# A change to a kernel

A Trainium2 kernel in Tile for eight cores. Each change is traced through the code before it is run; then its result is given, and at the end why.

## The inputs

From the reference program:

~~~python
D_MODEL = 1024
BATCH = 1
SEQ = 256
DEPTH = 2
N_MIXERS = 2
HEAD_DIM = 64
MIX_WIDTH = D_MODEL
MEM_HEADS = 4
MEM_WIDTH = MEM_HEADS * HEAD_DIM
TOK_WIDTH = MIX_WIDTH - MEM_WIDTH
MEM_LEN = 256
S5_GROUP_CH = 16
S5_GROUPS = TOK_WIDTH // S5_GROUP_CH
S5_STATE = 64
DT_MIN = 0.001
DT_MAX = 0.1
MOBA_HEADS = TOK_WIDTH // HEAD_DIM
MOBA_BLOCK = 256
MOBA_TOPK = 3
Q_CHUNK = 32
FFN_HIDDEN = -(-(8 * D_MODEL) // (3 * 256)) * 256
N_S5_LAYERS = (DEPTH + 1) // 2
N_MOBA_LAYERS = DEPTH // 2
RMS_EPS = 1e-6
NEG_INF = -1e30
kernel_name = "hybrid_s5_moba_memory_trunk"
~~~

The reference program's inputs, by name, type and shape, before any split over the cores:

~~~text
x: bfloat16 [1, 256, 1024]
mem: bfloat16 [1, 256, 1024]
mem_norm_g: bfloat16 [1024]
w_mem_kv: bfloat16 [1024, 512]
mix_norm_g: bfloat16 [2, 1024]
s5_w_in: bfloat16 [1, 1024, 1024]
s5_lambda_re: bfloat16 [1, 48, 64]
s5_lambda_im: bfloat16 [1, 48, 64]
s5_log_dt: bfloat16 [1, 48]
s5_b_re: bfloat16 [1, 48, 64, 16]
s5_b_im: bfloat16 [1, 48, 64, 16]
s5_c_re: bfloat16 [1, 48, 16, 64]
s5_c_im: bfloat16 [1, 48, 16, 64]
s5_d: bfloat16 [1, 768]
s5_w_glu: bfloat16 [1, 768, 768]
s5_b_glu: bfloat16 [1, 768]
moba_w_in: bfloat16 [1, 1024, 2560]
w_out: bfloat16 [2, 1024, 1024]
ffn_norm_g: bfloat16 [2, 1024]
w_gate: bfloat16 [2, 1024, 2816]
w_up: bfloat16 [2, 1024, 2816]
w_down: bfloat16 [2, 2816, 1024]
final_norm_g: bfloat16 [1024]
~~~

## The kernel

This version passes the check below. Parts that the changes do not touch are left out, as marked.

~~~python
import numpy as np
import concourse.bass as bass
import concourse.tile as tile
from concourse import mybir
from concourse.masks import make_identity
BF = mybir.dt.bfloat16
F16 = mybir.dt.float16
F32 = mybir.dt.float32
ALU = mybir.AluOpType
ACTF = mybir.ActivationFunctionType
AX = mybir.AxisListType
ET = mybir.EngineType
ALL = ("core_a", "core_b", "hbm")
GROUPS = [list(range(8))]
EPS = 1e-6
MAGIC = 12582912.0
TWO_PI = 6.283185307179586
# ... lines 18 to 23 stand in the diff
        "s5_b_re": (None, ALL, None, None),
        "s5_b_im": (None, ALL, None, None),
        "s5_c_re": (None, ALL, None, None),
        "s5_c_im": (None, ALL, None, None),
        "s5_d": (None, ALL),
        "s5_w_glu": (None, None, ALL),
# ... lines 30 to 57 left out
def kernel(tc, ins, outs):
    nc = tc.nc
    V, A, P, T, S = nc.vector, nc.scalar, nc.gpsimd, nc.tensor, nc.sync
    out = outs[0]
    core_tab = nc.inline_tensor(_core_table(), name="core_tab")
    lane_tab = nc.inline_tensor(_lane_table(), name="lane_tab")
    x = ins["x"][0]
    mem = ins["mem"][0]
    def after(dma, ins_):
        if ins_ is not None:
            tc.add_manual_dep(dma.ins, ins_.ins.name, mybir.DependencyInfo(mybir.DependencyClass.Sync, mybir.DependencyReason.DATA), reason="load pacing")
        return dma
# ... lines 70 to 74 left out
    ):
        def sb(shape, dt, name):
            return sp.tile(shape, dt, name=name)
        def rot(shape, dt, tag, bufs=2):
            return rp.tile(shape, dt, name=tag, tag=tag, bufs=bufs)
        def ps_mm(shape, name, dt=F32):
            return pp.tile(shape, dt, name=name, tag="mm", bufs=4)
        def ps_tp(shape, name, dt=BF):
            return pp.tile(shape, dt, name=name, tag="tp", bufs=3)
        def ps_sm(shape, name, dt=F32):
# ... lines 85 to 97 stand in the diff
        bglu = sb([96, 1], BF, "bglu")
        gfr = sb([4, 256], BF, "gfr")
        win = wp.tile([128, 8, 160], BF, name="win")
        wkv = wp.tile([128, 8, 96], BF, name="wkv")
        wglu = wp.tile([96, 8, 96], BF, name="wglu")
        wo = [wp.tile([128, 8, 128], BF, name=f"wo{l}") for l in range(2)]
        wgu = [wp.tile([128, 8, 2, 352], BF, name=f"wgu{l}") for l in range(2)]
        wd = [wp.tile([128, 3, 1024], BF, name=f"wd{l}") for l in range(2)]
        ctab = wp.tile([128, 202], F32, name="ctab")
# ... lines 107 to 179 stand in the diff
        P.iota(ntab[:, 0:4], [[-1, 4]], base=3, channel_multiplier=0, allow_small_or_imprecise_dtypes=True)
        P.iota(ntab[:, 4:9], [[1, 5]], base=0, channel_multiplier=0, allow_small_or_imprecise_dtypes=True)
        P.iota(ntab[:, 9:73], [[4, 64]], base=0, channel_multiplier=0, allow_small_or_imprecise_dtypes=True)
        gm = wp.tile([128, 2], F32, name="gm")
# ... lines 184 to 188 left out
        mhalf = wp.tile([128, 2], F32, name="mhalf")
# ... lines 190 to 195 left out
        for ri in range(2):
# ... lines 197 to 199 left out
        sel4 = wp.tile([4, 128], BF, name="sel4")
        V.tensor_copy(sel4[:].rearrange("p (b q) -> p b q", b=4), ident[0:4, 0:4].unsqueeze(2).to_broadcast([4, 4, 32]))
        identh = wp.tile([128, 128], F16, name="identh")
        V.tensor_copy(identh[:], ident[:])
        nident = wp.tile([128, 128], F16, name="nident")
        V.tensor_scalar_mul(nident[:], ident[:], -1.0)
        identf = wp.tile([128, 128], F32, name="identf")
# ... lines 207 to 212 stand in the diff
        ag_s = [[sb([128, 8, 1], F32, f"ag_s{l}{h}") for h in range(2)] for l in range(3)]
# ... lines 214 to 220 stand in the diff
        ):
            sem_of = {id(t): s for t, s in zip(recvs, cc_.sems)}
            def gather(dst, src):
                s = sem_of[id(dst)]
                inc = cc_.remote_dma_broadcast_einops(dst[:], src, remote_sem=s, repeat="R p f -> S p R f")
                cc_.wait_inc(s, inc, acquire=[dst[:]])
            def alltoall(dst, src, pat, **kw):
                s = sem_of[id(dst)]
                inc = cc_.remote_dma_broadcast_einops(dst[:], src, remote_sem=s, rearrange=pat, **kw)
                cc_.wait_inc(s, inc, acquire=[dst[:]])
            def rstd_from(ss, r):
# ... lines 232 to 263 stand in the diff
            V.tensor_copy(lam[:].rearrange("p a b -> p (a b)"), rT[:])
            ld = sb([128, 2, 3], F32, "ld")
            V.tensor_tensor(ld[:], lam[:], dt[:].unsqueeze(1).to_broadcast([128, 2, 3]), op=ALU.mult)
            mag = sb([128, 3, 9], F32, "mag")
            V.tensor_tensor(mag[:], ld[:, 0, :].unsqueeze(2).to_broadcast([128, 3, 9]),
                            ntab[:, 0:9].unsqueeze(1).to_broadcast([128, 3, 9]), op=ALU.mult)
            A.activation(mag[:].rearrange("p a b -> p (a b)"), mag[:].rearrange("p a b -> p (a b)"), ACTF.Exp)
# ... lines 271 to 293 stand in the diff
            P.memset(m4[:, :, :, 0:1], 0.0)
            bd = sb([128, 2, 3, 32], BF, "bd")
            P.tensor_tensor(bd[:].rearrange("p r a (g c) -> p (r a) g c", g=2),
                            bc[:].rearrange("p r a c -> p (r a) c").unsqueeze(2).to_broadcast([128, 6, 2, 16]),
                            gm[:].unsqueeze(1).unsqueeze(3).to_broadcast([128, 6, 2, 16]), op=ALU.mult)
# ... lines 299 to 301 left out
            P.tensor_tensor(dsum[:], den[:, 0], den[:, 1], op=ALU.add)
            pw = sb([128, 2, 3, 9], F32, "pw")
            V.tensor_tensor(pw[:], tr[:], mag[:].unsqueeze(1).to_broadcast([128, 2, 3, 9]), op=ALU.mult)
            w1p = {}
            pairs = {"ir": (1, 0), "rr": (0, 0), "ii": (1, 1), "ri": (0, 1)}
# ... lines 307 to 324 stand in the diff
                wps = ps_mm([128, 3, 128], f"w1ps{ri}")
                for q in range(3):
                    T.matmul(wps[:, q], w1p[a][:, q].rearrange("p j c -> p (j c)"), identh[:], start=True, stop=False)
                    T.matmul(wps[:, q], w1p[b][:, q].rearrange("p j c -> p (j c)"), idn[:], start=False, stop=True)
                A.copy(w1[ri][:].rearrange("p a n -> p (a n)"), wps[:].rearrange("p a n -> p (a n)"))
            make_w1(0)
            make_w1(1)
            V.tensor_copy(cc[:, :, 1, :], cc[:, :, 0, :])
# ... lines 333 to 345 stand in the diff
            P.tensor_tensor(fq[:], nm[:], lp[:, 1:2].to_broadcast([128, 2, 3]), op=ALU.mult)
            ff = sb([128, 2, 3], F32, "ff")
            P.tensor_tensor(ff[:, 0], fp[:, 0], fq[:, 1], op=ALU.add)
            P.tensor_tensor(ff[:, 1], fp[:, 1], fq[:, 0], op=ALU.subtract)
            qa = sb([128, 2, 3, 5], F32, "qa")
            qb = sb([128, 2, 3, 5], F32, "qb")
            qn = sb([128, 2, 3, 5], F32, "qn")
            P.tensor_tensor(qa[:], pw[:, :, :, 4:9], ff[:, 0].unsqueeze(1).unsqueeze(3).to_broadcast([128, 2, 3, 5]), op=ALU.mult)
# ... lines 354 to 379 stand in the diff
                            gm[:].unsqueeze(1).unsqueeze(3).to_broadcast([128, 6, 2, 16]), op=ALU.mult)
            cw = {}
            def make_cw(key, eng):
                qr, cr = {"ii": (1, 1), "rr": (0, 0), "ri": (0, 1), "ir": (1, 0)}[key]
                cw[key] = sb([128, 3, 5, 32], F32, "cw_" + key)
                eng.tensor_tensor(cw[key][:], qn[:, qr].unsqueeze(3).to_broadcast([128, 3, 5, 32]),
# ... lines 386 to 417 stand in the diff
            ec = ek[:, 0].unsqueeze(1).to_broadcast([128, 2, 3, 64])
            es = ek[:, 1:3]
            f1 = lambda t: t[:].rearrange("p r a k -> p (r a k)")
# ... lines 421 to 430 left out
            V.tensor_tensor(p1[:, :, :, 1:65], w[:], ec, op=ALU.mult)
            V.tensor_tensor(p2[:, :, :, 1:65], w[:], es, op=ALU.mult)
            for q in range(3):
                for ri in range(2):
                    for j in range(4):
                        T.matmul(tps[32 * j:32 * j + 32, q], bd[:, ri, q, :],
# ... lines 437 to 444 stand in the diff
                ks = slice(32 * h, 32 * h + 32)
                y = ps_mm([128, 128], f"y{h}")
                steps = [dtoe, toe, (0, p1, 0), (1, p1, 1), (1, p2, 0), (0, p2, 1)]
                for i in range(4):
                    for si, st in enumerate(steps):
                        for q in range(3):
                            o = y[32 * q:32 * q + 32, 32 * i:32 * i + 32]
                            if st is dtoe or st is toe:
                                T.matmul(o, st[:, q, 32 * i:32 * i + 32], U[:, q, h, :],
                                         start=(si == 0), stop=False, tile_position=(0, 32 * q))
                            else:
                                wi, src, part = st
                                T.matmul(o, cfa[wi][:, q, 4 + i, :], src[:, part, q, ks],
                                         start=False, stop=(si == 5), tile_position=(0, 32 * q))
                A.activation(y_own[h][:], y[0:96, :], ACTF.Gelu)
# ... lines 460 to 495 stand in the diff
                A.activation(pr[:, 0:nk], s_in, ACTF.Exp, bias=bias, scale=scale, accum_out=rs[:])
                V.reciprocal(rs[:], rs[:])
                V.tensor_scalar_mul(pr[:, 0:nk], pr[:, 0:nk], rs[:])
                return pr
            def flip(pr, nk, tag, ev):
                n = nk // 128
                tp = ps_tp([128, 2, 128], "tp_" + tag, F16)
                for k in range(n):
                    T.transpose(tp[:, k, :], pr[:, 128 * k:128 * k + 128], identh[:])
# ... lines 505 to 521 stand in the diff
                    T.matmul(z[:], wglu[:, k, :], ag_y[h][:, k, :], start=(k == 0), stop=(k == 7))
                th = rot([96, 128], F32, "th")
                A.activation(th[:], z[:], ACTF.Tanh, bias=bh[:], scale=0.5)
                pT = flip(prm0[h], 256, "m", V)
                mo = ps_mm([128, 128], f"mo{h}")
                for k in range(2):
                    T.matmul(mo[96:128, :], vm[:, k, :], pT[:, k, :], start=(k == 0), stop=(k == 1), tile_position=(0, 96))
# ... lines 529 to 535 stand in the diff
                for i, (lhs, rhs) in enumerate(terms):
                    T.matmul(acc[:], lhs, rhs, start=(i == 0), stop=False)
                for k in range(8):
                    T.matmul(acc[:], wo[l][:, k, :], ag_m[l][h][:, k, :], start=False, stop=(k == 7))
                return acc
            def share_x(acc, g, dst, l, h):
                snd = rot([128, 128], F16, "snd", 4)
                d = A.mul(snd[:], acc[:], g)
                gather(dst, snd[:])
                A.copy(hi[l][h][:], acc[:])
                sq = rot([128, 128], BF, "sq")
                V.tensor_tensor(sq[:], hi[l][h][:], hi[l][h][:], op=ALU.mult)
                ssp = ps_sm([128, 1], f"ssp{l}{h}")
                T.matmul(ssp[:], sq[:], ones1[:], start=True, stop=True)
# ... lines 550 to 556 stand in the diff
                ss = rot([128, 1], F32, "ss", 3)
                V.tensor_reduce(ss[:], src[:].rearrange("p r o -> p (r o)"), axis=AX.X, op=ALU.add)
                r = rot([128, 1], F32, "rcol", 3)
                rstd_from(ss[:], r[:])
                return r
            def gate_up(l, h, src, ssrc):
# ... lines 563 to 580 left out
            def hid_T(hid):
                hT = rot([128, 3, 128], F16, "hT")
                tp = ps_tp([128, 2, 128], "tp_hid", F16)
# ... lines 584 to 590 left out
            def down(l, h, hT, extra=None):
                part = rot([128, 1024], F16, "part")
                for c in range(4):
                    dn = ps_mm([128, 256], f"do{l}{h}{c}")
                    for j, (o, n) in enumerate(HT):
                        T.matmul(dn[:], hT[0:n, j], wd[l][0:n, j, 256 * c:256 * c + 256], start=(j == 0), stop=(j == 2 and extra is None))
                    if extra is not None:
                        T.matmul(dn[:], extra, place[:, 2 * c:2 * c + 2].rearrange("p a q -> p (a q)"), start=False, stop=True)
                    if c % 2 == 0:
                        A.copy(part[:, 256 * c:256 * c + 256], dn[:])
                    else:
# ... lines 602 to 638 stand in the diff
                rq = rot([128, 2], F32, "rq")
                V.tensor_scalar_mul(rq[:, 0:1], r[:], -0.125)
                V.tensor_scalar_mul(rq[:, 1:2], r[:], 0.125)
                pj = ps_mm([128, 416], f"pj{h}")
                for k in range(8):
                    T.matmul(pj[:], xk(src, k), wmo[:, k, :], start=(k == 0), stop=(k == 7))
                qk = rot([128, 256], F16, "qk")
                V.tensor_scalar_mul(qk[:, 0:128], pj[:, 0:128], rq[:, 0:1])
                A.mul(qk[:, 128:256], pj[:, 128:256], r[:])
                qm = rot([128, 64], F32, "qm")
                A.mul(qm[:], pj[:, 352:416], rq[:, 1:2])
                tqk = ps_tp([128, 2, 128], f"tqk{h}", F16)
                T.transpose(tqk[:, 0], qk[:, 0:128], identh[:])
                T.transpose(tqk[:, 1], qk[:, 128:256], identh[:])
                V.tensor_copy(qT[h][:], tqk[:, 0])
                A.copy(kT[:, 128 * h:128 * h + 128], tqk[:, 1])
                tqm = ps_sm([64, 128], f"tqm{h}")
                T.transpose(tqm[:], qm[:], identf[:])
                qmT = rot([64, 128], F32, "qmT")
                A.copy(qmT[:], tqm[:])
                nk = 128 * (h + 1)
                prs = []
                ss_ = []
                for a in range(2):
# ... lines 663 to 668 stand in the diff
                    V.tensor_tensor_reduce(sbs[:, 0:nk], ss_[a][:, 0:nk], alibi[a][:, 256 - nk:256], 1.0, 3e38, ALU.add, ALU.min, mn[:])
# ... lines 670 to 676 stand in the diff
                for a in range(2):
                    for k in range(h + 1):
                        T.matmul(ao[0:96, :], va[a][:, k, :], pts[a][:, k, :], start=(n == 0), stop=(n == 2 * h + 1))
                        n += 1
                pT = flip(prm, 256, "m", V)
                for k in range(2):
# ... lines 683 to 694 stand in the diff
            def last_b(h):
                x3 = ps_mm([128, 256], f"x3_{h}")
                for q in range(4):
                    T.matmul(x3[32 * q:32 * q + 32, :], selb[:], rs_1[h][:, 256 * q:256 * q + 256], start=True, stop=True, tile_position=(0, 32 * q))
                sq = rot([128, 256], BF, "sq3")
# ... lines 700 to 710 left out
                for q in range(4):
                    dst = out[0, 128 * h:128 * h + 128, 256 * q:256 * q + 256].rearrange("(r a j) f -> a j r f", r=2, j=4)
                    (S if q % 2 else A).dma_start(out=dst, in_=ag_o[h][32 * q:32 * q + 16].rearrange("a (j r) f -> a j r f", j=4))
            hid = gate_up(1, 0, ag_x[2][0], ag_s[2][0])
            last_a(0, hid)
            hid = gate_up(1, 1, ag_x[2][1], ag_s[2][1])
# ... lines 717 to 721 stand in the diff
~~~

## The check

Each version is built for the chip and then run in the instruction-level simulator with its race detector on. The run must end, and the outputs must be finite and agree with the reference within bounds. A version can fail by a data race, a semaphore race, a deadlock, NaN or inf, wrong values, a read of memory that it has not written, or a refusal by the build. The simulator fills memory that was never written with NaN and refuses most reads of bytes that still belong to an earlier tile. Tile gives a tile its slot at its first write; tiles of one tag take their slots in the order in which the code first writes them, while other ready work may be reordered; a deadlock over slots is found when the kernel is built.

## Change 1, to the kernel above

~~~diff
--- before.py
+++ after.py
@@ -18,6 +18,7 @@
 HT = ((0, 128), (128, 128), (256, 96))
 def input_shard_spec():
     return {
+        "mem": (None, ALL, None),
         "s5_lambda_re": (None, ALL, None),
         "s5_lambda_im": (None, ALL, None),
         "s5_log_dt": (None, ALL),
@@ -85,13 +86,11 @@
             return pp.tile(shape, dt, name=name, tag="sm", bufs=1)
         def kcols(w, start, n):
             return w.rearrange("(k p) n -> p k n", p=128)[:, :, bass.ds(start, n)]
-        x_sb = sb([128, 2, 1024], BF, "x_sb")
-        m_sb = sb([128, 2, 1024], BF, "m_sb")
+        xm = sb([64, 1024], BF, "xm")
+        xo = sb([128, 2, 128], BF, "xo")
         prow = sb([6, 128], BF, "prow")
         ldt = sb([2, 3], BF, "ldt")
-        grow = sb([16, 128], BF, "grow")
-        mrow = sb([8, 128], BF, "mrow")
-        frow = sb([2, 128], BF, "frow")
+        grow = sb([26, 128], BF, "grow")
         bc = sb([128, 2, 3, 16], BF, "bc")
         cc = sb([96, 2, 2, 64], BF, "cc")
         d_t = sb([32, 3], BF, "d_t")
@@ -107,73 +106,59 @@
         lane = wp.tile([128, 416], F32, name="lane")
         wmo = wp.tile([128, 8, 416], BF, name="wmo")
         gfin = wp.tile([128, 256], F32, name="gfin")
-        def load_x(h):
-            return x[128 * h:128 * h + 128, :].rearrange("(c j) n -> j c n", j=4)
-        S.dma_start(out=x_sb[:, 0, :], in_=load_x(0))
-        S.dma_start(out=ldt[:], in_=ins["s5_log_dt"][0].rearrange("(a b) -> b a", b=2))
-        S.dma_start(out=prow[0:3, :], in_=ins["s5_lambda_re"][0].rearrange("(a b) p -> a (b p)", b=2))
+        S.dma_start(out=xm[32:64, :], in_=mem)
+        A.dma_start(out=ldt[:], in_=ins["s5_log_dt"][0].rearrange("(a b) -> b a", b=2))
+        A.dma_start(out=prow[0:3, :], in_=ins["s5_lambda_re"][0].rearrange("(a b) p -> a (b p)", b=2))
         A.dma_start(out=prow[3:6, :], in_=ins["s5_lambda_im"][0].rearrange("(a b) p -> a (b p)", b=2))
-        A.dma_start(out=grow[:], in_=ins["mix_norm_g"].rearrange("l (k p) -> (l k) p", p=128))
+        A.dma_start(out=grow[0:16, :], in_=ins["mix_norm_g"].rearrange("l (k p) -> (l k) p", p=128))
         pid = nc.sync.partition_id()
+        S.dma_start(out=xm[0:32, :], in_=x.rearrange("(h c j) n -> h j c n", h=2, j=4)[bass.ds(pid // 4, 1), bass.ds(pid % 4, 1)].rearrange("a b c n -> (a b c) n"))
         warm = sb([128, 1], F32, "warm")
         V.memset(warm[:], 0.0)
         A.activation(warm[:], warm[:], ACTF.Exp)
+        A.dma_start(out=grow[16:24, :], in_=ins["mem_norm_g"].rearrange("(k p) -> k p", p=128))
+        A.dma_start(out=grow[24:26, :], in_=ins["ffn_norm_g"][:, :])
         for ri, sfx in enumerate(("re", "im")):
             A.dma_start(out=bc[:, ri], in_=ins["s5_b_" + sfx][0].rearrange("(a b) p c -> (b p) a c", b=2))
         S.dma_start(out=win[:, :, 0:96], in_=kcols(ins["s5_w_in"][0], pid * 96, 96))
-        S.dma_start(out=x_sb[:, 1, :], in_=load_x(1))
         for ri, sfx in enumerate(("re", "im")):
             S.dma_start(out=cc[:, ri, 0, :], in_=ins["s5_c_" + sfx][0].rearrange("g c p -> (g c) p"))
         S.dma_start(out=d_t[:], in_=ins["s5_d"][0].rearrange("(a q) -> q a", a=3))
-        S.dma_start(out=mrow[:], in_=ins["mem_norm_g"].rearrange("(k p) -> k p", p=128))
-        S.dma_start(out=m_sb[:], in_=mem.rearrange("(h p) n -> p h n", p=128))
+        S.dma_start(out=ctab[:], in_=core_tab[bass.ds(pid, 1), :].to_broadcast([128, 202]))
         S.dma_start(out=wkv[:, :, 0:64], in_=kcols(ins["w_mem_kv"], (pid // 2) * 64, 64))
+        S.dma_start(out=win[:, :, 96:160], in_=kcols(ins["s5_w_in"][0], (pid // 2) * 64 + 768, 64))
         S.dma_start(out=wkv[:, :, 64:96], in_=kcols(ins["w_mem_kv"], pid * 32 + 256, 32))
-        S.dma_start(out=win[:, :, 96:160], in_=kcols(ins["s5_w_in"][0], (pid // 2) * 64 + 768, 64))
-        S.dma_start(out=wglu[:], in_=ins["s5_w_glu"][0].rearrange("(k p) n -> p k n", p=96))
         S.dma_start(out=bglu[:], in_=ins["s5_b_glu"].rearrange("o n -> n o"))
-        S.dma_start(out=ctab[:], in_=core_tab[bass.ds(pid, 1), :].to_broadcast([128, 202]))
-        S.dma_start(out=frow[:], in_=ins["ffn_norm_g"][:, :])
-        def load_wo(l, dep=None):
-            after(S.dma_start(out=wo[l][0:96], in_=ins["w_out"][l, 0:768].rearrange("(k p) n -> p k n", p=96)), dep)
-            return after(S.dma_start(out=wo[l][96:128], in_=ins["w_out"][l, 768:1024].rearrange("(k p) n -> p k n", p=32)), dep)
-        def load_gu(l, q, dep=None):
-            i, hf = q // 2, q % 2
-            return after(S.dma_start(out=wgu[l][:, 4 * hf:4 * hf + 4, i, :],
-                                     in_=ins[("w_gate", "w_up")[i]][l].rearrange("(k p) n -> p k n", p=128)[:, 4 * hf:4 * hf + 4, :]), dep)
-        def load_wd(l, j, dep=None):
-            if j:
-                return after(S.dma_start(out=wd[l][0:96, 2, :], in_=ins["w_down"][l, 256:352, :]), dep)
-            return after(S.dma_start(out=wd[l][:, 0:2, :], in_=ins["w_down"][l, 0:256, :].rearrange("(j p) n -> p j n", p=128)), dep)
+        tail = [S.dma_start(out=wglu[:], in_=ins["s5_w_glu"][0].rearrange("(k p) n -> p k n", p=96))]
+        def paced(out_, in_):
+            tail.append(after(S.dma_start(out=out_, in_=in_), tail[-2] if len(tail) > 1 else None))
+        for h in range(2):
+            paced(xo[:, h, :], x[128 * h:128 * h + 128, bass.ds(pid * 128, 128)].rearrange("(c j) n -> j c n", j=4))
+        def load_wo(l):
+            paced(wo[l][0:96, 0:4], ins["w_out"][l, 0:384].rearrange("(k p) n -> p k n", p=96))
+            paced(wo[l][0:96, 4:8], ins["w_out"][l, 384:768].rearrange("(k p) n -> p k n", p=96))
+            paced(wo[l][96:128], ins["w_out"][l, 768:1024].rearrange("(k p) n -> p k n", p=32))
+        def load_gu(l):
+            for i in range(2):
+                for q in range(4):
+                    paced(wgu[l][:, 2 * q:2 * q + 2, i, :], ins[("w_gate", "w_up")[i]][l].rearrange("(k p) n -> p k n", p=128)[:, 2 * q:2 * q + 2, :])
+        def load_wd(l):
+            for j in range(2):
+                paced(wd[l][:, j, :], ins["w_down"][l, 128 * j:128 * j + 128, :])
+            paced(wd[l][0:96, 2, :], ins["w_down"][l, 256:352, :])
         load_wo(0)
-        g0 = load_gu(0, 0)
-        g1 = load_gu(0, 1)
-        g2 = load_gu(0, 2, g0)
-        g3 = load_gu(0, 3, g1)
-        load_wd(0, 0, g2)
-        load_wd(0, 1, g3)
+        paced(lane[:], lane_tab[:, :])
+        paced(gfr[:], ins["final_norm_g"].rearrange("(q n) -> q n", q=4))
+        load_gu(0)
+        load_wd(0)
         mw = ins["moba_w_in"][0]
-        def load_mo(part, dep=None):
-            o, n, st = ((0, 128, (pid + pid // 2) * 64), (128, 128, (pid + pid // 2) * 64 + 768),
-                        (256, 96, pid * 96 + 1536), (352, 64, (pid // 2) * 64 + 2304))[part]
-            after(S.dma_start(out=wmo[:, :, o:o + n], in_=kcols(mw, st, n)), dep)
-        def load_tabs(dep=None):
-            after(S.dma_start(out=lane[:], in_=lane_tab[:, :]), dep)
-            after(S.dma_start(out=gfr[:], in_=ins["final_norm_g"].rearrange("(q n) -> q n", q=4)), dep)
-        later = [
-            lambda d: load_mo(0, d),
-            lambda d: load_mo(1, d),
-            lambda d: (load_mo(2, d), load_mo(3, d)),
-            lambda d: (load_tabs(d), load_wo(1, d)),
-            lambda d: (load_gu(1, 0, d),),
-            lambda d: (load_gu(1, 1, d),),
-            lambda d: (load_gu(1, 2, d),),
-            lambda d: (load_gu(1, 3, d),),
-            lambda d: (load_wd(1, 0, d), load_wd(1, 1, d)),
-        ]
-        def next_load(dep):
-            if later:
-                later.pop(0)(dep)
+        for o, n, st in ((0, 128, (pid + pid // 2) * 64), (128, 128, (pid + pid // 2) * 64 + 768),
+                         (256, 96, pid * 96 + 1536), (352, 64, (pid // 2) * 64 + 2304)):
+            for q in range(2):
+                paced(wmo[:, 4 * q:4 * q + 4, o:o + n], kcols(mw, st, n)[:, 4 * q:4 * q + 4, :])
+        load_wo(1)
+        load_gu(1)
+        load_wd(1)
         ident = wp.tile([128, 128], BF, name="ident")
         make_identity(nc, ident[:])
         ntab = wp.tile([128, 73], F32, name="ntab")
@@ -207,6 +192,7 @@
         V.tensor_copy(identf[:], ident[:])
         rep32 = wp.tile([32, 4, 32], BF, name="rep32")
         V.tensor_copy(rep32[:], ident[0:32, 0:32].unsqueeze(1).to_broadcast([32, 4, 32]))
+        ag_h = [sb([128, 8, 256], F16, f"ag_h{i}") for i in range(2)]
         ag_y = [sb([96, 8, 128], F16, f"ag_y{h}") for h in range(2)]
         ag_m = [[sb([128, 8, 128], F16, f"ag_m{l}{h}") for h in range(2)] for l in range(2)]
         ag_x = [[sb([128, 8, 128], F16, f"ag_x{l}{h}") for h in range(2)] for l in range(3)]
@@ -214,7 +200,7 @@
         rs_0 = [sb([128, 8, 128], F16, f"rs_0{h}") for h in range(2)]
         rs_1 = [sb([128, 1024], F16, f"rs_1{h}") for h in range(2)]
         ag_o = [sb([128, 8, 256], BF, f"ag_o{h}") for h in range(2)]
-        recvs = ag_y + ag_m[0] + ag_m[1] + ag_x[0] + ag_x[1] + ag_x[2] + ag_s[0] + ag_s[1] + ag_s[2] + rs_0 + rs_1 + ag_o
+        recvs = ag_h + ag_y + ag_m[0] + ag_m[1] + ag_x[0] + ag_x[1] + ag_x[2] + ag_s[0] + ag_s[1] + ag_s[2] + rs_0 + rs_1 + ag_o
         with (
             tc.collective(replica_groups=GROUPS, shared_outs=[t[:] for t in recvs], sems=len(recvs)) as cc_,
             tc.manual_schedule(engines={ET.PE, ET.Activation, ET.DVE, ET.Pool}),
@@ -232,32 +218,12 @@
                 t = rot([128, 1], F32, "rstd_t", 4)
                 V.tensor_scalar(t[:], ss, 1.0 / 1024, EPS, ALU.mult, ALU.add)
                 P.tensor_tensor(r, t[:], mhalf[:, 0:1], op=ALU.pow)
-            def transposes(src, nm):
-                tps_ = [ps_tp([128, 4, 128], f"tp_{nm}{i}") for i in range(2)]
-                for k in range(8):
-                    T.transpose(tps_[k // 4][:, k % 4, :], src[:, 128 * k:128 * k + 128], ident[:])
-                return tps_
-            def evict(tp, dst, g, eng, i):
-                ks = slice(4 * i, 4 * i + 4)
-                if eng is A:
-                    for k in range(4):
-                        A.mul(dst[:, 4 * i + k, :], tp[i][:, k, :], g[:, 4 * i + k:4 * i + k + 1])
-                else:
-                    V.tensor_tensor(dst[:, ks, :], tp[i][:], g[:, ks].unsqueeze(2).to_broadcast([128, 4, 128]), op=ALU.mult)
-            rst_x = sb([128, 2], F32, "rst_x")
-            rst_m = sb([128, 2], F32, "rst_m")
-            ss_x = sb([128, 4], F32, "ss_x")
-            def sumsq(src, dst):
-                junk = rot([128, 1024], BF, "sq_junk")
-                A.activation(junk[:], src, ACTF.Square, accum_out=dst)
-            xT = [sb([128, 8, 128], F16, f"xT{h}") for h in range(2)]
             rT = ps_sm([128, 6], "rT", BF)
             dps = ps_mm([128, 3], "dps")
             T.matmul(dps[:], sel2[:], ldt[:], start=True, stop=True)
             T.transpose(rT[:], prow[:], ident[0:6, 0:6])
-            tpx = transposes(x_sb[:, 0, :], "x0")
-            gT = ps_mm([128, 16], "gT", BF)
-            T.transpose(gT[:], grow[:], ident[0:16, 0:16])
+            gT = ps_mm([128, 26], "gT", BF)
+            T.transpose(gT[:], grow[:], ident[0:26, 0:26])
             dt = sb([128, 3], F32, "dt")
             A.activation(dt[:], dps[:], ACTF.Exp)
             lam = sb([128, 2, 3], F32, "lam")
@@ -271,23 +237,34 @@
             thf = sb([128, 3], F32, "thf")
             V.tensor_scalar_mul(thf[:], ld[:, 1, :], 1.0 / TWO_PI)
             f2 = lambda t: t.rearrange("p a b c -> p (a b c)")
-            def phases(n0, n, nm):
+            def phases(n0, n, nm, E):
                 ph = sb([128, 2, 3, n], F32, nm)
                 phr = sb([128, 2, 3, n], F32, nm + "_r")
-                V.tensor_tensor(ph[:, 1], thf[:].unsqueeze(2).to_broadcast([128, 3, n]),
+                E.tensor_tensor(ph[:, 1], thf[:].unsqueeze(2).to_broadcast([128, 3, n]),
                                 ntab[:, n0:n0 + n].unsqueeze(1).to_broadcast([128, 3, n]), op=ALU.mult)
-                V.tensor_scalar_add(ph[:, 0], ph[:, 1], 0.25)
-                V.tensor_scalar(f2(phr[:]), f2(ph[:]), MAGIC, MAGIC, ALU.add, ALU.subtract)
-                V.tensor_tensor(f2(ph[:]), f2(ph[:]), f2(phr[:]), op=ALU.subtract)
+                E.tensor_scalar_add(ph[:, 0], ph[:, 1], 0.25)
+                E.tensor_scalar(f2(phr[:]), f2(ph[:]), MAGIC, MAGIC, ALU.add, ALU.subtract)
+                E.tensor_tensor(f2(ph[:]), f2(ph[:]), f2(phr[:]), op=ALU.subtract)
                 return ph
-            ph = phases(0, 9, "ph")
+            ssx = sb([64, 1], F32, "ssx")
+            junk = sb([64, 1024], BF, "junk")
+            A.activation(junk[:], xm[:], ACTF.Square, accum_out=ssx[:])
+            ph = phases(0, 9, "ph", V)
+            phb = phases(9, 64, "phb", P)
+            sin_warm = sb([128, 1], F32, "sin_warm")
             tr = sb([128, 2, 3, 9], F32, "tr")
             A.activation(f2(tr[:]), f2(ph[:]), ACTF.Sin, scale=TWO_PI)
-            gx = sb([128, 16], F32, "gx")
-            V.tensor_copy(gx[:], gT[:])
-            evict(tpx, xT[0], gx, V, 0)
-            evict(tpx, xT[0], gx, A, 1)
-            sumsq(x_sb[:, 0, :], ss_x[:, 0:1])
+            gx = sb([128, 27], F32, "gx")
+            V.tensor_copy(gx[:, 0:26], gT[:])
+            rxm = sb([64, 1], F32, "rxm")
+            V.tensor_scalar(ssx[:], ssx[:], 1.0 / 1024, EPS, ALU.mult, ALU.add)
+            P.tensor_tensor(rxm[:], ssx[:], mhalf[0:64, 0:1], op=ALU.pow)
+            xn = sb([64, 1024], F16, "xn")
+            V.tensor_scalar_mul(xn[:], xm[:], rxm[:])
+            xT = [sb([128, 8, 32], F16, f"xT{i}") for i in range(2)]
+            tpx = ps_tp([128, 8, 64], "tpx", F16)
+            for k in range(8):
+                T.transpose(tpx[:, k, :], xn[:, 128 * k:128 * k + 128], identh[0:64, 0:64])
             m4 = sb([128, 2, 3, 64], F32, "m4")
             for ri in range(2):
                 P.tensor_copy(m4[:, ri], mag[:, :, 8:9].to_broadcast([128, 3, 64]))
@@ -307,18 +284,22 @@
             def make_w1p(key):
                 ar, br = pairs[key]
                 w1p[key] = sb([128, 3, 4, 32], F16, "w1p_" + key)
-                (P if key == "ir" else V).tensor_tensor(
+                V.tensor_tensor(
                     w1p[key][:], pw[:, ar, :, 0:4].unsqueeze(3).to_broadcast([128, 3, 4, 32]),
                     bd[:, br].unsqueeze(2).to_broadcast([128, 3, 4, 32]), op=ALU.mult)
-            for key in ("ir", "rr", "ii", "ri"):
+            V.tensor_tensor(xT[0][:], tpx[:, :, 0:32], gx[:, 0:8].unsqueeze(2).to_broadcast([128, 8, 32]), op=ALU.mult)
+            gather(ag_h[0], xT[0][:].rearrange("p k c -> p (k c)"))
+            for key in ("rr", "ii", "ri", "ir"):
                 make_w1p(key)
+            for k in range(8):
+                A.mul(xT[1][:, k, :], tpx[:, k, 32:64], gx[:, 16 + k:17 + k])
+            gather(ag_h[1], xT[1][:].rearrange("p k c -> p (k c)"))
             V.reciprocal(dsum[:], dsum[:])
-            u = [None, None]
-            def project(h):
-                u[h] = ps_mm([128, 96], f"u{h}")
-                for k in range(8):
-                    T.matmul(u[h][:], xT[h][:, k, :], win[:, k, 0:96], start=(k == 0), stop=(k == 7))
-            project(0)
+            ek = sb([128, 3, 3, 64], F32, "ek")
+            A.activation(f2(ek[:, 0:2]), f2(phb[:]), ACTF.Sin, scale=TWO_PI)
+            A.activation(ek[:, 2].rearrange("p a n -> p (a n)"), phb[:, 1].rearrange("p a n -> p (a n)"), ACTF.Sin, scale=-TWO_PI)
+            gelu_warm = sb([128, 1], F32, "gelu_warm")
+            A.activation(gelu_warm[:], ek[:, 2, 2, 63:64], ACTF.Gelu)
             w1 = [sb([128, 3, 128], F16, f"w1_{ri}") for ri in range(2)]
             def make_w1(ri):
                 a, b, idn = (("rr", "ii", nident), ("ri", "ir", identh))[ri]
@@ -333,13 +314,29 @@
             cps = ps_tp([128, 2, 96], "cps")
             for ri in range(2):
                 T.transpose(cps[:, ri], cc[:, ri].rearrange("p d q -> p (d q)"), ident[0:96, 0:96])
-            tpx1 = transposes(x_sb[:, 1, :], "x1")
+            dcol_ps = ps_sm([128, 3], "dcol_ps")
+            T.matmul(dcol_ps[:], rep32[:].rearrange("p a b -> p (a b)"), d_t[:], start=True, stop=True)
+            dcol = sb([128, 3], F32, "dcol")
+            A.copy(dcol[:], dcol_ps[:])
+            dtoe = sb([128, 3, 128], BF, "dtoe")
+            for q in range(3):
+                A.mul(dtoe[:, q], ident[:], dcol[:, q:q + 1])
+            def hx(i, k, a, b):
+                return ag_h[i][:, a:b, 32 * k:32 * k + 32]
+            U = sb([128, 3, 2, 32], F16, "U")
+            ups = ps_mm([128, 3, 2, 32], "ups")
+            for q in range(3):
+                for k in range(8):
+                    rhs4 = ag_h[0][:, :, 32 * k:32 * k + 32].rearrange("p (h j) c -> p h j c", h=2)
+                    for j in range(4):
+                        T.matmul(ups[32 * j:32 * j + 32, q], win[:, k, 32 * q:32 * q + 32], rhs4[:, :, j, :],
+                                 start=(k == 0), stop=(k == 7), tile_position=(0, 32 * j))
+            A.copy(U[:].rearrange("p q h c -> p (q h c)"), ups[:].rearrange("p q h c -> p (q h c)"))
             lp = sb([128, 2, 3], F32, "lp")
             nm = sb([128, 2, 3], F32, "nm")
             P.tensor_scalar_add(nm[:, 0], pw[:, 0, :, 5], -1.0)
             P.tensor_copy(nm[:, 1], pw[:, 1, :, 5])
             P.tensor_tensor(lp[:], lam[:], dsum[:].unsqueeze(1).to_broadcast([128, 2, 3]), op=ALU.mult)
-            rstd_from(ss_x[:, 0:1], rst_x[:, 0:1])
             fp = sb([128, 2, 3], F32, "fp")
             fq = sb([128, 2, 3], F32, "fq")
             P.tensor_tensor(fp[:], nm[:], lp[:, 0:1].to_broadcast([128, 2, 3]), op=ALU.mult)
@@ -354,26 +351,6 @@
             P.tensor_tensor(qb[:], pw[:, :, :, 4:9], ff[:, 1].unsqueeze(1).unsqueeze(3).to_broadcast([128, 2, 3, 5]), op=ALU.mult)
             P.tensor_tensor(qn[:, 0], qa[:, 0], qb[:, 1], op=ALU.subtract)
             P.tensor_tensor(qn[:, 1], qa[:, 1], qb[:, 0], op=ALU.add)
-            ek = sb([128, 3, 3, 64], F32, "ek")
-            phb = phases(9, 64, "phb")
-            A.activation(f2(ek[:, 0:2]), f2(phb[:]), ACTF.Sin, scale=TWO_PI)
-            A.activation(ek[:, 2].rearrange("p a n -> p (a n)"), phb[:, 1].rearrange("p a n -> p (a n)"), ACTF.Sin, scale=-TWO_PI)
-            ue = sb([128, 3, 2, 32], F16, "ue")
-            U = sb([128, 3, 2, 32], F16, "U")
-            V.tensor_scalar_mul(ue[:, :, 0, :], u[0][:].rearrange("p (q c) -> p q c", q=3), rst_x[:, 0:1])
-            evict(tpx1, xT[1], gx, V, 0)
-            evict(tpx1, xT[1], gx, V, 1)
-            sumsq(x_sb[:, 1, :], ss_x[:, 1:2])
-            gelu_warm = sb([128, 1], F32, "gelu_warm")
-            A.activation(gelu_warm[:], ek[:, 2, 2, 63:64], ACTF.Gelu)
-            dcol_ps = ps_sm([128, 3], "dcol_ps")
-            T.matmul(dcol_ps[:], rep32[:].rearrange("p a b -> p (a b)"), d_t[:], start=True, stop=True)
-            dcol = sb([128, 3], F32, "dcol")
-            A.copy(dcol[:], dcol_ps[:])
-            dtoe = sb([128, 3, 128], BF, "dtoe")
-            for q in range(3):
-                A.mul(dtoe[:, q], ident[:], dcol[:, q:q + 1])
-            project(1)
             cd = sb([128, 2, 3, 32], BF, "cd")
             V.tensor_tensor(cd[:].rearrange("p r a (g c) -> p (r a) g c", g=2),
                             cps[:].rearrange("p r (a g c) -> p (r a) g c", g=2, a=3),
@@ -386,32 +363,32 @@
                                   cd[:, cr].unsqueeze(2).to_broadcast([128, 3, 5, 32]), op=ALU.mult)
             make_cw("ii", P)
             make_cw("rr", V)
-            rstd_from(ss_x[:, 1:2], rst_x[:, 1:2])
             make_cw("ri", P)
-            make_cw("ir", P)
-            place = sb([128, 8, 128], BF, "place")
-            P.tensor_tensor(place[:], ident[:].unsqueeze(1).to_broadcast([128, 8, 128]), ctab[:, 2:10].unsqueeze(2).to_broadcast([128, 8, 128]), op=ALU.mult)
-            V.tensor_scalar_mul(ue[:, :, 1, :], u[1][:].rearrange("p (q c) -> p q c", q=3), rst_x[:, 1:2])
-            V.transpose(U[:].rearrange("p q h c -> p (q h c)"), ue[:].rearrange("p q h c -> p (q h c)"))
+            make_cw("ir", V)
             v = [ps_mm([128, 2, 3, 64], f"v{sw}") for sw in range(2)]
             for sw in range(2):
                 for ri in range(2):
                     for q in range(3):
                         T.matmul(v[sw][:, ri, q], w1[ri ^ sw][:, q], U[:, q].rearrange("p h c -> p (h c)"), start=True, stop=True)
-            sc8 = sb([128, 2], F32, "sc8")
-            V.tensor_scalar_mul(sc8[:], rst_x[:], 0.125)
             bh = sb([96, 1], F32, "bh")
             V.tensor_scalar_mul(bh[:], bglu[:], 0.5)
-            mT = [sb([128, 8, 128], F16, f"mT{h}") for h in range(2)]
-            gTm = ps_sm([128, 10], "gTm", BF)
-            T.transpose(gTm[:, 0:8], mrow[:], ident[0:8, 0:8])
-            T.transpose(gTm[:, 8:10], frow[:], ident[0:2, 0:2])
-            gm8 = sb([128, 11], F32, "gm8")
-            A.copy(gm8[:, 0:10], gTm[:])
-            tpm0 = transposes(m_sb[:, 0, :], "m0")
-            evict(tpm0, mT[0], gm8, A, 0)
-            evict(tpm0, mT[0], gm8, A, 1)
-            sumsq(m_sb[:, 0, :], ss_x[:, 2:3])
+            qm_ps = ps_mm([64, 256], "qm_ps")
+            for k in range(8):
+                T.matmul(qm_ps[:], win[:, k, 96:160], hx(0, k, 0, 8), start=(k == 0), stop=(k == 7))
+            qm0 = sb([64, 256], F32, "qm0")
+            A.mul(qm0[:], qm_ps[:], 0.125)
+            kvp = ps_mm([96, 256], "kvp")
+            for k in range(8):
+                T.matmul(kvp[:], wkv[:, k, :], hx(1, k, 0, 8), start=(k == 0), stop=(k == 7))
+            km = sb([64, 256], F32, "km")
+            A.copy(km[:], kvp[0:64, :])
+            vT = sb([96, 256], F16, "vT")
+            A.copy(vT[64:96, :], kvp[64:96, :])
+            vps = ps_tp([128, 2, 32], "vps", F16)
+            for t in range(2):
+                T.transpose(vps[:, t], vT[64:96, 128 * t:128 * t + 128], identh[64:96, 64:96])
+            vm = sb([128, 2, 32], F16, "vm")
+            A.copy(vm[:].rearrange("p a n -> p (a n)"), vps[:].rearrange("p a n -> p (a n)"))
             V.tensor_tensor(cfa[0][:, :, 3:8, :], cw["rr"][:], cw["ii"][:], op=ALU.subtract)
             toe = sb([128, 3, 128], F16, "toe")
             tps = ps_tp([128, 3, 128], "tps", F32)
@@ -437,8 +414,6 @@
                                  cfa[ri][:, q, 3 - j:7 - j, :].rearrange("p a c -> p (a c)"),
                                  start=(ri == 0), stop=(ri == 1), tile_position=(0, 32 * j))
             A.copy(toe[:].rearrange("p a n -> p (a n)"), tps[:].rearrange("p a n -> p (a n)"))
-            tpm1 = transposes(m_sb[:, 1, :], "m1")
-            sumsq(m_sb[:, 1, :], ss_x[:, 3:4])
             y_own = [sb([96, 128], F16, f"y_own{h}") for h in range(2)]
             yh = [sb([96, 128], F16, f"yh{h}") for h in range(2)]
             def emit_y(h):
@@ -460,36 +435,10 @@
                 gather(ag_y[h], y_own[h][:])
             emit_y(0)
             emit_y(1)
-            j8 = sb([128, 8], F32, "j8")
-            V.tensor_tensor_reduce(j8[:], gx[:, 8:16], ctab[:, 2:10], 1.0, 0.0, ALU.mult, ALU.add, gm8[:, 10:11])
-            km = sb([64, 256], F32, "km")
-            vm = sb([128, 2, 32], F16, "vm")
-            qm0 = sb([64, 256], F32, "qm0")
-            kv = [None, None]
-            evict(tpm1, mT[1], gm8, V, 0)
-            evict(tpm1, mT[1], gm8, V, 1)
-            for h in range(2):
-                rstd_from(ss_x[:, 2 + h:3 + h], rst_m[:, h:h + 1])
-                P.tensor_scalar_mul(yh[h][:], y_own[h][:], 0.5)
             exp_warm = sb([96, 1], F32, "exp_warm")
             A.activation(exp_warm[:], y_own[1][:, 0:1], ACTF.Exp, scale=0.0)
-            qm_ps = ps_mm([64, 256], "qm_ps")
-            for h in range(2):
-                for k in range(8):
-                    T.matmul(qm_ps[:, 128 * h:128 * h + 128], win[:, k, 96:160], xT[h][:, k, :], start=(k == 0), stop=(k == 7))
-            A.copy(qm0[:], qm_ps[:])
-            def mem_kv(h):
-                kv[h] = ps_mm([128, 96], f"kv{h}")
-                for k in range(8):
-                    T.matmul(kv[h][:], mT[h][:, k, :], wkv[:, k, :], start=(k == 0), stop=(k == 7))
-                kt = rot([128, 64], F32, "kt")
-                V.tensor_scalar_mul(kt[:], kv[h][:, 0:64], rst_m[:, h:h + 1])
-                ktp = ps_mm([64, 128], f"ktp{h}")
-                T.transpose(ktp[:], kt[:], identf[:])
-                V.tensor_copy(km[:, 128 * h:128 * h + 128], ktp[:])
-                V.tensor_scalar_mul(vm[:, h, :], kv[h][:, 64:96], rst_m[:, h:h + 1])
-            mem_kv(0)
-            mem_kv(1)
+            place = sb([128, 8, 128], BF, "place")
+            P.tensor_tensor(place[:], ident[:].unsqueeze(1).to_broadcast([128, 8, 128]), ctab[:, 2:10].unsqueeze(2).to_broadcast([128, 8, 128]), op=ALU.mult)
             def softmax_T(s_in, nk, bias, scale, tag, ev):
                 pr = rot([128, 256], F16, "pr_" + tag)
                 rs = rot([128, 1], F32, "rs_" + tag)
@@ -505,17 +454,31 @@
                 pT = rot([128, 2, 128], F16, "pT_" + tag)
                 (A.copy if ev is A else ev.tensor_copy)(pT[:, 0:n].rearrange("p a q -> p (a q)"), tp[:, 0:n].rearrange("p a q -> p (a q)"))
                 return pT
-            def mem_softmax(qm, tag, scale=None):
+            def mem_scores(qm, tag):
                 s = ps_mm([128, 256], "ms_" + tag)
                 for i in range(2):
                     T.matmul(s[:, 128 * i:128 * i + 128], qm, km[:, 128 * i:128 * i + 128], start=True, stop=True)
+                return s
+            def mem_softmax(s):
                 nmax = rot([128, 1], F32, "mmax")
                 V.reduce_max(nmax[:], s[:], axis=AX.X, negate=True)
-                if scale is not None:
-                    V.tensor_tensor(nmax[:], nmax[:], scale, op=ALU.mult)
-                return softmax_T(s[:], 256, nmax[:], 1.0 if scale is None else scale, "m", V)
+                return softmax_T(s[:], 256, nmax[:], 1.0, "m", V)
             mix = [[sb([128, 128], F16, f"mix{l}{h}") for h in range(2)] for l in range(2)]
-            prm0 = [mem_softmax(qm0[:, 128 * h:128 * h + 128], f"l0{h}", sc8[:, h:h + 1]) for h in range(2)]
+            prm0 = [mem_softmax(mem_scores(qm0[:, 128 * h:128 * h + 128], f"l0{h}")) for h in range(2)]
+            for h in range(2):
+                V.tensor_scalar_mul(yh[h][:], y_own[h][:], 0.5)
+            j8 = sb([128, 8], F32, "j8")
+            V.tensor_tensor_reduce(j8[:], gx[:, 8:16], ctab[:, 2:10], 1.0, 0.0, ALU.mult, ALU.add, gx[:, 26:27])
+            alibi = []
+            for a in range(2):
+                it = sb([128, 256], F32, f"alibi{a}")
+                V.tensor_scalar_mul(it[:], lane[:, 160:416], ctab[:, a:a + 1])
+                alibi.append(it)
+            selb = sb([128, 32], F16, "selb")
+            V.tensor_copy(selb[:], lane[:, 0:32])
+            gps = ps_mm([128, 256], "gps")
+            T.matmul(gps[:], sel4[:], gfr[:], start=True, stop=True)
+            V.tensor_copy(gfin[:], gps[:])
             for h in range(2):
                 z = ps_mm([96, 128], f"z{h}")
                 for k in range(8):
@@ -529,7 +492,6 @@
                 A.copy(mix[0][h][96:128, :], mo[96:128, :])
                 d = V.scalar_tensor_tensor(mix[0][h][0:96, :], th[:], 1.0, yh[h][:], ALU.add, ALU.mult)
                 gather(ag_m[0][h], mix[0][h][:])
-                next_load(d)
             hi = [[sb([128, 128], F16, f"hi{l}{h}") for h in range(2)] for l in range(3)]
             def out_proj(l, h, terms):
                 acc = ps_mm([128, 128], f"x1_{l}{h}")
@@ -550,7 +512,6 @@
                 ssc = rot([128, 1], F32, "ssc", 4)
                 V.tensor_copy(ssc[:], ssp[:])
                 gather(ag_s[l][h], ssc[:])
-                next_load(d)
             def xk(src, k):
                 return src[:, k, :]
             def norm_of(src):
@@ -602,37 +563,25 @@
                         d = V.tensor_copy(part[:, 256 * c:256 * c + 256], dn[:])
                 return part, d
             for h in range(2):
-                share_x(out_proj(0, h, [(x_sb[:, h, 128 * k:128 * k + 128], place[:, k, :]) for k in range(8)]), gm8[:, 8:9], ag_x[0][h], 0, h)
+                share_x(out_proj(0, h, [(xo[:, h, :], ident[:])]), gx[:, 24:25], ag_x[0][h], 0, h)
             def ffn0_a(h):
                 hid = gate_up(0, h, ag_x[0][h], ag_s[0][h])
                 part, d = down(0, h, hid_T(hid))
                 alltoall(rs_0[h], part[:].rearrange("p (r f) -> p r f", r=8), "R p S f -> S p R f")
-                next_load(d)
             def ffn0_b(h):
                 acc = ps_mm([128, 128], f"x2_{h}")
                 T.matmul(acc[:], identh[:], hi[0][h][:], start=True, stop=False)
                 for k in range(8):
                     T.matmul(acc[:], rs_0[h][:, k, :], identh[:], start=False, stop=(k == 7))
-                share_x(acc, gm8[:, 10:11], ag_x[1][h], 1, h)
+                share_x(acc, gx[:, 26:27], ag_x[1][h], 1, h)
             ffn0_a(0)
             hid1 = gate_up(0, 1, ag_x[0][1], ag_s[0][1])
             ffn0_b(0)
             part, d = down(0, 1, hid_T(hid1))
             alltoall(rs_0[1], part[:].rearrange("p (r f) -> p r f", r=8), "R p S f -> S p R f")
-            next_load(d)
-            alibi = []
-            for a in range(2):
-                it = sb([128, 256], F32, f"alibi{a}")
-                V.tensor_scalar_mul(it[:], lane[:, 160:416], ctab[:, a:a + 1])
-                alibi.append(it)
-            selb = sb([128, 32], F16, "selb")
-            V.tensor_copy(selb[:], lane[:, 0:32])
             qT = [sb([128, 128], F16, f"qT{h}") for h in range(2)]
             kT = sb([128, 256], F16, "kT")
             va = [sb([128, 2, 96], F16, f"va{a}") for a in range(2)]
-            gps = ps_mm([128, 256], "gps")
-            T.matmul(gps[:], sel4[:], gfr[:], start=True, stop=True)
-            V.tensor_copy(gfin[:], gps[:])
             def attend(h):
                 src = ag_x[1][h]
                 r = norm_of(ag_s[1][h])
@@ -663,6 +612,9 @@
                     s = ps_mm([128, 256], f"s{h}{a}")
                     T.matmul(s[:, 0:nk], qT[h][64 * a:64 * a + 64, :], kT[64 * a:64 * a + 64, 0:nk], start=True, stop=True)
                     ss_.append(s)
+                sm = mem_scores(qmT[:], f"l1{h}")
+                if h == 0:
+                    ffn0_b(1)
                 for a in range(2):
                     sbs = rot([128, 256], F32, "sbs")
                     mn = rot([128, 1], F32, "mn")
@@ -670,7 +622,7 @@
                     prs.append(softmax_T(sbs[:, 0:nk], nk, mn[:], -1.0, f"h{a}", V))
                 for a in range(2):
                     V.scalar_tensor_tensor(va[a][:, h, :], pj[:, 256:352], r[:], ctab[:, 10 + 96 * a:106 + 96 * a], ALU.mult, ALU.mult)
-                prm = mem_softmax(qmT[:], f"l1{h}")
+                prm = mem_softmax(sm)
                 pts = [flip(prs[a], nk, f"h{a}", V if a else A) for a in range(2)]
                 ao = ps_mm([128, 128], f"ao{h}")
                 n = 0
@@ -683,12 +635,10 @@
                     T.matmul(ao[96:128, :], vm[:, k, :], pT[:, k, :], start=(k == 0), stop=(k == 1), tile_position=(0, 96))
                 d = V.tensor_copy(mix[1][h][:], ao[:])
                 gather(ag_m[1][h], mix[1][h][:])
-                next_load(d)
             attend(0)
-            ffn0_b(1)
             attend(1)
             for h in range(2):
-                share_x(out_proj(1, h, [(identh[:], hi[1][h][:])]), gm8[:, 9:10], ag_x[2][h], 2, h)
+                share_x(out_proj(1, h, [(identh[:], hi[1][h][:])]), gx[:, 25:26], ag_x[2][h], 2, h)
             def last_a(h, hid):
                 part, _ = down(1, h, hid_T(hid), hi[2][h][:])
                 alltoall(rs_1[h], part[:], "R (S a) f -> S (R a) f", sizes={"a": 16})
@@ -717,5 +667,3 @@
             last_b(0)
             last_a(1, hid)
             last_b(1)
-            while later:
-                next_load(None)
~~~

### Trace

1. Hunks in order.
- Input spec: `mem` becomes sharded on its token axis.
- Tiles: `x_sb`, `m_sb`, `mrow`, `frow` go; `xm [64,1024]`, `xo [128,2,128]` and `grow [26,128]` come.
- Loads: a paced list on S replaces `next_load`.
- New receive tiles `ag_h[0..1]` join `recvs`, and so the semaphores.
- Prologue: `transposes`, `evict`, `sumsq` go; `ssx`, `rxm`, `xn`, `tpx`, two gathers and `phb` on Pool come.
- U now comes from `ups` (tag mm), and `dcol` moves up.
- Memory projections become `qm_ps`, `kvp` (mm) and `vps` (tp).
- `mem_softmax` is split into `mem_scores` and `mem_softmax`; `alibi`, `selb` and `gps` move up.
- `gm8` columns become `gx` columns; layer 0's residual uses `xo` and `ident`.
- In `attend`, the scores `sm` and the call `ffn0_b(1)` move between the score matmuls and the softmaxes.
- The tail loop over `later` goes.

2. Shards. `mem` on a core is 1024 wide with 256/8 = 32 rows, so `xm[32:64, :]` fits. For x, `"(h c j) n -> h j c n"` gives h=2, j=4, c=32. Core 0 takes h=0,j=0; core 5 takes h=1,j=1; core 7 takes h=1,j=3. Thirty-two rows each fill `xm[0:32]`. Both halves are written before `A.activation(junk[:], xm[:], ...)`.

3. Does the gathered order match? `hx(0,k,0,8)` yields columns (rank, c), so column 128h+32j+c, which is token 128h+4c+j. The old load and the new `xo` load both use `"(c j) n -> j c n"`, the same order. `mem` tokens are permuted for neither `km` nor `vm`, which both come from `kvp`. The order agrees.

4. U. The old path block-transposed `ue[32j+c, q, h, ch]` into partition 32j+ch. The new `ups[32*j:32*j+32, q]` has channels ch on partitions and free (h, c) from `rhs4[:, :, j, :]`. Same layout. Flags: for q=0, k=0 the four j matmuls start in four different quadrants; k=7 stops them; q=1 then starts on finished groups. The PSUM page of the Trainium skill has `first_mm` clear bits, not data, by bank and quadrant, so the finished q=0 sums survive. The tile is 768 bytes, within one bank.

5. Gains. `gx` columns: 0:8 and 8:16 from `mix_norm_g`, 16:24 from `mem_norm_g`, 24:26 from `ffn_norm_g`, and 26 written by the `V.tensor_tensor_reduce` on `gx[:, 8:16]`. `V.tensor_copy(gx[:, 0:26], gT[:])` precedes all uses, and column 26 is first read in `ffn0_b`, after the reduce. Column 24 replaces `gm8[:, 8:9]`, 25 replaces 9, 26 replaces 10. They agree.

6. Memory keys and values. Rows 64:96 of `kvp` go to `vT[64:96]`, and the transposes use `identh[64:96, 64:96]`, the same partitions. `vT[0:64]` is never written, and never read. The 0.125 that was in `sc8` is now in `A.mul(qm0[:], qm_ps[:], 0.125)`, with the row norm already in `xn`. Values hold.

7. Engine legality. Pool in `phases(9, 64, "phb", P)` reads `thf` and `ntab`, both SBUF. `P.tensor_tensor(rxm...)` is SBUF too. `sin_warm` is never written, never read. `V.tensor_scalar_mul(yh...)` follows `emit_y`. `lane` and `gfr` are loaded by `paced` before `alibi` and `gps`.

8. Early PSUM slots. mm in order: dps, gT, w1ps0, w1ps1, ups, v0, v1, qm_ps, kvp. With 4 slots, ups takes one freed by dps after its Exp. At kvp the possible holders are v0, v1, qm_ps and itself: four, enough. tp has 3: tpx, cps, vps, tps; tps waits for tpx, whose readers (V and the eight `A.mul`) stand earlier. No cycle here.

9. Pacing. `tail[-2]` at the first `paced` call gives None with one entry; from the second onward it names the load two earlier, already issued on S. It only points backwards.

10. `attend(0)`. The mm tiles: `pj`, then `s00`, `s01` from the loop over a, then `sm = mem_scores(qmT[:], f"l1{h}")`. That is four, and `ps_mm` gives `bufs=4`. Then `if h == 0: ffn0_b(1)` writes a fifth: `acc = ps_mm([128, 128], f"x2_{h}")`. Is any of the four free by then?
- `pj`: its last reader is `V.scalar_tensor_tensor(va[a][:, h, :], pj[:, 256:352], ...)`, after the call.
- `s00`, `s01`: read by `V.tensor_tensor_reduce(sbs[:, 0:nk], ss_[a]...)`, after the call.
- `sm`: read by `V.reduce_max(nmax[:], s[:], ...)` in `mem_softmax(sm)`, after the call.
None is free. `T.matmul(acc[:], identh[:], hi[0][h][:], ...)` must wait for a DVE instruction placed later.

11. Can DVE reach that instruction? `ffn0_b(1)` calls `share_x`, whose DVE work is `V.tensor_tensor(sq[:], hi[l][h][:], ...)`, fed by `A.copy(hi[l][h][:], acc[:])`, which needs `acc`, and then `V.tensor_copy(ssc[:], ssp[:])`. Both stand in the code before the `sbs` reduce. The context is `tc.manual_schedule(engines={ET.PE, ET.Activation, ET.DVE, ET.Pool})`, which names DVE, so by its name DVE keeps the written order; the Trainium skill does not say more of it. Then DVE waits on ACT, ACT on PE, PE on a slot, and the slot on DVE. The cycle closes.

12. Did the old order have it? Before, `mem_softmax` allocated its scores after both reduces and the `va` ops, and `ffn0_b(1)` ran after `attend(0)`, so four were never held across a fifth. The call with h=1 skips `ffn0_b`, and its four tiles fit. The first `ffn0_b(0)` runs outside `attend`, with no `pj` held. If DVE could instead be reordered, the reduces of `s00` would be ready and would free a slot; that is the one escape.

13. Weighing. Layouts, gains, shards and space (about 20 KiB of row buffers removed against about 16 KiB added) show no fault. The slot cycle of steps 10 and 11 holds for the written order and would be met at build time, before any value is computed. Forecast: deadlock over the mm slots, with a pass only if DVE's listed order is not binding.

Verdict before the run: it deadlocks (chance of passing: 13 in 100).

### Result

The version deadlocked.

~~~text
concourse.bass_interp.DeadlockException: Deadlock detected!
Tile x2_1_1107 (needed by I-1108, InstMatmult from kernel.py::573) is waiting for a slot of tag 'mm' of pool 'ps' (bufs=4); all of that tag's slots are held by ms_l10_1104, pj0_1077, s00_1100, s01_1102.
If the tiles on a line above must be live at the same time, raise bufs= for their tag or give some of them another tag.
Core 0, ins I-1109, InstMatmult from kernel.py::575 deadlocked waiting for instruction I-1108, InstMatmult from kernel.py::573 to start in instruction I-1109
Core 0, ins I-1110, InstMatmult from kernel.py::575 deadlocked waiting for instruction I-1109, InstMatmult from kernel.py::575 to start in instruction I-1110
Core 0, ins I-1111, InstMatmult from kernel.py::575 deadlocked waiting for instruction I-1110, InstMatmult from kernel.py::575 to start in instruction I-1111
Core 0, ins I-1118, InstActivation from kernel.py::505 deadlocked waiting for instruction I-1116, InstMatmult from kernel.py::575 to complete in instruction I-1118
Core 0, ins I-1119, InstRemoteDMABroadcastHostgenTriggerAnt from kernel.py::211 deadlocked waiting for instruction I-1118,
~~~

## Trying a fix

Step 10 found it. The message's `x2_1_1107`, first written by I-1108 in `ffn0_b(1)`, is the fifth `mm` tile against bufs=4; `pj0_1077`, `s00_1100`, `s01_1102` and `ms_l10_1104` hold the slots. Writing the memory scores after the call leaves one slot free.

~~~diff
--- before.py
+++ after.py
@@ -613,7 +613,7 @@
                     T.matmul(s[:, 0:nk], qT[h][64 * a:64 * a + 64, :], kT[64 * a:64 * a + 64, 0:nk], start=True, stop=True)
                     ss_.append(s)
-                sm = mem_scores(qmT[:], f"l1{h}")
                 if h == 0:
                     ffn0_b(1)
+                sm = mem_scores(qmT[:], f"l1{h}")
                 for a in range(2):
                     sbs = rot([128, 256], F32, "sbs")
~~~

At the call only `pj`, `s00` and `s01` are held, so `acc` is the fourth tile. Its readers, `A.mul` and `A.copy` in `share_x`, stand before the memory scores, which can then take its slot. By `ao` the DVE readers of all four remaining tiles have been issued. `qmT` stays live across the call, but `share_x` rotates other tags. The main risk is a value fault or race in the rebuilt prologue that the deadlock hid. Chance of passing: 82 in 100.

The patched version passed the check.

The patched version passed, which bears out the count of three held slots at the call. The patch cures the fault and keeps `ffn0_b(1)` inside `attend(0)`. It gives up having the memory-score matmuls of `attend(0)` ahead of the matmuls of `ffn0_b(1)`, which need `rs_0[1]`. For h=1 the patch changes nothing. The patched version was not run on a chip.

## Why change 1 failed

The deciding rule is the four slots of tag `mm`, given by `bufs=4` in `ps_mm`, with DVE kept in written order, which the name `tc.manual_schedule` suggests and the deadlock bears out. The DVE link of the cycle is read from the code.

In the kernel before the change, `ffn0_b(1)` followed `attend(0)`, and the memory scores were written after both reduces and the `va` reads.

On a chip. The build stops while the instructions are being ordered, so no program exists and nothing reaches a chip.

The trace in hindsight. The forecast before the run was right, and steps 10 and 11 decided it: the first counts the four holders, the second gives the cycle through DVE.

Step 11 reads the written order of DVE off the name `manual_schedule`, a guess that the result bears out. The escape left in steps 12 and 13, a reordered DVE, did not occur. No second fault stood behind the deadlock: the patched version passes with the rest of the change in it, as steps 2 to 9 expected.

To carry over. When a call is moved into the middle of a block with its own tiles, count the tiles of the tag it takes from that still have a use later in the code. If they fill `bufs`, check that all the remaining uses of one of them can run without waiting, through data or through an engine's order, for the first write of the new tile.
